# A change to a kernel

A Trainium2 kernel in raw Bass. Each change is traced through the code before it is run; then its result is given, and at the end why.

## The inputs

From the reference program:

~~~python
D_MODEL = 1024
BATCH = 1
SEQ = 512
DEPTH = 2
GRID_W = 64
CTX_LEN = 256
N_MIXERS = 3
DN_ALPHA = (2 * DEPTH) ** 0.25
DN_BETA = (8 * DEPTH) ** -0.25
LN_EPS = 1e-5
RK_HEAD = 64
RK_HEADS = D_MODEL // RK_HEAD
RK_DECAY_LORA = 64
RK_ICLR_LORA = 64
RK_GATE_LORA = 128
RK_DECAY_SCALE = math.exp(-0.5)
RK_GN_EPS = 64e-5
POOL_WINDOWS = (2, 4, 8, 16)
POOL_GROUP = D_MODEL // len(POOL_WINDOWS)
GDN_HEAD = 128
GDN_HEADS = D_MODEL // GDN_HEAD
GDN_CONV = 4
GDN_CHUNK = 64
GDN_NORM_EPS = 1e-6
GDN_IN = 4 * D_MODEL + 4 * GDN_HEADS
D_FF = 2816
N_EXPERTS = 8
TOP_K = 2
D_FF_EXPERT = 1408
N_RWKV_LAYERS = len(range(0, DEPTH, N_MIXERS))
N_POOL_LAYERS = len(range(1, DEPTH, N_MIXERS))
N_GDN_LAYERS = len(range(2, DEPTH, N_MIXERS))
N_DENSE_LAYERS = len(range(0, DEPTH, 2))
N_MOE_LAYERS = len(range(1, DEPTH, 2))
DEPTH_2 = 1
HEAD_DIM = 64
MIX_WIDTH = D_MODEL
WIDTH_A = MIX_WIDTH // 2
WIDTH_B = MIX_WIDTH - WIDTH_A
N_HEADS_A = WIDTH_A // HEAD_DIM
CONV_WIDTH = 3
def setup_inputs(seed=0):
    out = dict(first_inputs(seed))
    for name, value in second_inputs(seed + 1).items():
        if name != "x":
            out[name + "_2"] = value
    return out
def setup_inputs(seed=0):
    import zlib
    import numpy as np
    out = dict(_drawn_inputs(seed))
    spreads = {}
    factors = {'ctx': 5.675,
     'c_ctx': 5.844,
     'rk_w1': 3.408,
     'rk_w2': 3.507,
     'rk_k_k': 6.218,
     'rk_lnx_g': 3.09,
     'rk_lnx_b': 8.0,
     'moe_router_b': 5.662,
     'norm1_g_2': 3.198,
     'q_norm_a_2': 8.0,
     'k_norm_a_2': 8.0,
     'q_norm_b_2': 8.0,
     'k_norm_b_2': 8.0,
     'lambda_q1_2': 3.799,
     'lambda_k1_2': 3.555,
     'lambda_q2_2': 4.277,
     'lambda_k2_2': 3.64,
     'conv_b_2': 5.056}
    for name, (base, spread) in spreads.items():
        noise = np.random.default_rng([zlib.crc32(name.encode()), seed]).standard_normal(out[name].shape)
        drawn = base * np.exp(spread * noise) if base else spread * noise
        out[name] = jnp.asarray(drawn.astype(out[name].dtype))
    for name, factor in factors.items():
        out[name] = (out[name] * factor).astype(out[name].dtype)
    return out
~~~

## The kernel

This version passes the check below. Parts that the changes do not touch are left out, as marked.

~~~python
from contextlib import ExitStack
import numpy as np
from concourse import mybir
from concourse.bass import AP, IndirectOffsetOnAxis, ds
F32 = mybir.dt.float32
I32 = mybir.dt.int32
F32R = mybir.dt.float32r
ALU = mybir.AluOpType
ACT = mybir.ActivationFunctionType
AX = mybir.AxisListType.X
P = 128
D = 1024
KT = D // P
SEQ = 512
# ... lines 15 to 20 left out
NE = 8
FE = 1408
ET = FE // P
TT = SEQ // P
# ... lines 25 to 35 left out
NCH = TOK // CH
CCH = CTX // CH
SLOTS = 3
SLOT = FT * P
# ... lines 40 to 58 left out
class Marks:
# ... lines 60 to 62 left out
    def at(self, name, it=0):
        return it * len(self.names) + self.names.index(name) + (1 + self.first)
# ... lines 65 to 72 left out
class Ring:
    def __init__(self, nc, ctx):
        with nc.sbuf_tensor("w_ring_parts", [P, SLOTS * SLOT], F32R) as self.parts:
            pass
        self.all = ctx.enter_context(nc.sbuf_tensor("w_ring", [P, SLOTS * SLOT], F32))
        self.buf = [self.all[:, s * SLOT:(s + 1) * SLOT] for s in range(SLOTS)]
# ... lines 79 to 97 left out
        self.nc, self.ring, self.width = nc, ring, width
# ... lines 99 to 109 left out
        ring = self.ring
# ... lines 111 to 134 left out
        self.nc, self.ring, self.name, self.UP = kernel.nc, kernel.ring, name, up
# ... lines 136 to 147 left out
        before = item - 2
# ... lines 149 to 161 left out
    def up(self, pe, ps, n, hi, lo, entered=None):
        ring, s, w_hi, w_lo = self.ring, n % SLOTS, self.hi[n % 2], self.lo[n % 2]
# ... lines 164 to 176 left out
        ring, n = self.ring, self.UP + c
# ... lines 178 to 199 left out
class Entry:
    def __init__(self, kernel, ctx, name, src, own, gamma, beta, layer, scale, shift, SQ, R, H, HH=None, HL=None):
# ... lines 202 to 211 left out
        self.dve_m = kernel.marks(name + "_dve", (["s01", "s23", "s03"] + [f"c{k}" for k in range(KT)] if center else
                                                  ["q7", "q6", "s67", "q5", "s57"]) + ["by"] + ["scaled"] * center + ["plus", "rec"]
# ... lines 214 to 219 left out
    def tensor(self, pe, idle=None):
        ps, src, SQ, mean = self.k.ps, self.src, self.SQ, self.k.con("mean")
        if self.center:
            for x, part in enumerate((src[:, 6, :], src[:, 7, :], SQ[:, 2, :], SQ[:, 0, :])):
# ... lines 224 to 227 left out
                last = pe.matmul(ps[:, 6, :], mean, part, start=(x == 0), stop=(x == 3))
# ... lines 229 to 236 left out
        self.k.keep_warm(pe, *(idle or (5, 7 if self.center else 9)))
    def scalar_sums(self, act, weights):
        S, dve_m, act_m = self.nc.scalar, self.dve_m, self.act_m
# ... lines 240 to 249 left out
        S, dve_m, act_m = self.nc.scalar, self.dve_m, self.act_m
# ... lines 251 to 262 left out
    def vector_sums(self, dve, weights):
        V, SQ, R, src, own, dve_m, act_m, ps = (self.nc.vector, self.SQ, self.R, self.src, self.own, self.dve_m, self.act_m, self.k.ps)
# ... lines 265 to 287 left out
        V.reciprocal(R[:, :], R[:, :]).then_inc(*dve_m.did("rec"))
        dve.wait_ge(dve_m.sem, dve_m.at("rec"))
# ... lines 290 to 306 left out
class Norm:
    def __init__(self, kernel, src, gamma, beta, layer, scale, shift, SQ, R):
# ... lines 309 to 311 left out
        self.pe_m, self.act_m, self.dve_m, self.pool_m = (Marks(sem, names, at) for sem, names, at in zip(kernel.norm_sems, (
            ["mean", "var"], [f"q{k}" for k in tiles] + ["root"] + [f"x{k}" for k in tiles],
            ["s01", "s23", "s03"] + [f"c{k}" for k in tiles] + ["rec"] + [f"n{k}" for k in tiles] + [f"h{k}" for k in tiles],
# ... lines 315 to 319 left out
    def tensor(self, pe, idle):
        ps, src, SQ, mean = self.k.ps, self.src, self.SQ, self.k.con("mean")
        for x, part in enumerate((src[:, 6, :], src[:, 7, :], SQ[:, 2, :], SQ[:, 0, :])):
# ... lines 323 to 326 left out
            last = pe.matmul(ps[:, 6, :], mean, part, start=(x == 0), stop=(x == 3))
# ... lines 328 to 332 left out
        self.k.keep_warm(pe, 5, idle)
    def scalar(self, act, weights):
        S, src, dve_m, act_m = self.nc.scalar, self.src, self.dve_m, self.act_m
# ... lines 336 to 345 left out
    def vector(self, dve, weights):
        V, src, SQ, R, ps, dve_m, act_m = self.nc.vector, self.src, self.SQ, self.R, self.k.ps, self.dve_m, self.act_m
# ... lines 348 to 356 left out
        V.reciprocal(R[:, :], R[:, :]).then_inc(*dve_m.did("rec"))
        dve.wait_ge(dve_m.sem, dve_m.at("rec"))
# ... lines 359 to 382 left out
def project(pe, ring, ps, n, m_tiles, k_tiles, moving, width=BANK, between=None):
# ... lines 384 to 393 left out
class Kernel:
    def __init__(self, nc, A):
        self.nc, self.A = nc, A
        self.ctx = ExitStack()
        self.held = []
    def sb(self, ctx, name, *shape):
        return ctx.enter_context(self.nc.sbuf_tensor("sb_" + name, [P, *shape], F32))
    def right(self, ctx, name):
        return ctx.enter_context(self.nc.sbuf_tensor("sb_" + name, [P, KT, SEQ], F32, side="right"))
    def before(self, name, *shape):
        with self.nc.sbuf_tensor(f"sb_{name}", [P, *shape], F32) as early:
            pass
        return early
    def shared(self, ctx, name, *shape):
        with self.nc.sbuf_tensor(f"sb_{name}", [P, *shape], F32) as whole:
            pass
        return whole, ctx.enter_context(self.nc.sbuf_tensor(f"sb_{name}_rest", [P, *shape], F32R))
    def marks(self, name, names, first=0):
        return Marks(self.sem(name), names, first)
    def sem(self, name):
        sem = self.nc.alloc_semaphore(name=name)
        self.held.append(sem)
# ... lines 416 to 426 left out
    def keep_warm(self, pe, bank, products):
        for _ in range(products):
            pe.matmul(self.ps[:, bank, :], self.con("ones"), self.cst[:, 0:BANK], start=True, stop=True)
# ... lines 430 to 439 left out
            self.ps = ctx.enter_context(nc.psum_tensor("ps", [P, 8, BANK], F32))
# ... lines 441 to 460 left out
    def rwkv(self):
        YG = xr = self.B0
        with ExitStack() as mix:
# ... lines 464 to 466 left out
            s_wr = [self.sem(f"w_r_in{i}") for i in range(KT // 2)]
            with ExitStack() as parts:
                XKL, XVL, XVH = (parts.enter_context(self.nc.sbuf_tensor(f"sb_{n}", [P, KT, TOK], F32R)) for n in ("xk_lo", "xv_lo", "xv_hi"))
            with ExitStack() as xs:
                xk, xv = self.sb(xs, "xk", KT, TOK), self.sb(xs, "xv", KT, TOK)
                h, xx = self.sb(xs, "h", KT, TOK), self.sb(xs, "xx", KT, TOK)
                self.opening(h, xx, xk, xv, xr, TW, TA, TG, s_wr, KV1, s_kst, XKL, XVL, XVH)
            self.pairs(TW, TA, TG, YG, xr, s_wr, s_kst)
        self.give_back()
    def opening(self, h, xx, xk, xv, xr, TW, TA, TG, s_wr, KV1, s_kst, XKL, XVL, XVH):
        nc, A, ring, ps, mod = self.nc, self.A, self.ring, self.ps, self.mod
        S, V, G = nc.scalar, nc.vector, nc.gpsimd
# ... lines 479 to 485 left out
        dve_m = self.marks("mix_dve", [f"{q}{k}" for q in ("xw", "xa", "xk") for k in range(KT)] + ["xg"]
                           + [f"xv{k}" for k in range(KT)] + ["xr"])
# ... lines 488 to 495 left out
        raw = [ring.all[:, 2 * b * CHUNK:(2 * b + 1) * CHUNK] for b in range(2)]
        w_lo = [ring.parts[:, 2 * b * CHUNK:(2 * b + 1) * CHUNK] for b in range(2)]
        w_hi = [ring.parts[:, (2 * b + 1) * CHUNK:(2 * b + 2) * CHUNK] for b in range(2)]
        with ExitStack() as st:
# ... lines 500 to 513 left out
            with nc.Block() as block:
                @block.sync
                def _(sp):
# ... lines 517 to 534 left out
                    for i in range(NR):
                        sp.wait_ge(s_kd, KT - 1 + i // 2)
                        sp.wait_ge(s_vd, KT - 1 + i // 2)
                        sp.dma_start(ring.all[:, i * CHUNK:(i + 1) * CHUNK], A["w_r"][i]).then_inc(s_wr[i], 16)
                @block.tensor
                def _(pe):
# ... lines 541 to 583 left out
                    for k in range(KT):
                        last = lora(2, k, xr, ((0, SEQ),))
# ... lines 586 to 605 left out
                def _(act):
# ... lines 607 to 626 left out
                    def features(m):
                        for k in range(KT):
                            act.wait_ge(dve_m.sem, dve_m.at(f"x{'kv'[m]}{k}") if m == 0 else dve_m.at("xr"))
# ... lines 630 to 664 left out
                def _(pool):
# ... lines 666 to 680 left out
                    pool.wait_ge(dve_m.sem, dve_m.at("xr"))
# ... lines 682 to 686 left out
                def _(dve):
# ... lines 688 to 733 left out
                    for k in range(KT):
                        last = mix(5, xr, k, CTX)
# ... lines 736 to 741 left out
                    for k in range(KT):
                        last = mix(0, xr, k, CTX)
                    last.then_inc(*dve_m.did("xr"))
                    for k in range(KT):
                        rest_of(1, k)
                    for c in range(KT):
# ... lines 748 to 750 left out
                            dve.wait_ge(s_kst[b], (c // 2) * 16)
                        if c in SUM_AT:
                            at = 16 + 4 * SUM_AT[c]
                            V.tensor_tensor(mod[:, 0, at:at + 16, 0],
                                            ps[:, 4 * b + 2, HALF:HALF + 32].rearrange("p (a b) -> p a b", b=2)[:, :, 0],
                                            self.col("adab", at, 16), ALU.add).then_inc(s_mod, 1)
                        V.tensor_copy(KV[b][:, 1, :].rearrange("p (a n) -> p a n", a=2),
                                      ps[:, 4 * b + 2:4 * b + 4, 0:HALF]).then_inc(s_v, 1)
                        if c + 2 < KT and c not in SCALE_AT:
                            weights(c + 2)
                        for turn, cb in enumerate(SCALE_AT.get(c, ())):
                            if turn == 1:
                                weights(c + 2)
                            if cb == 4:
                                dve.wait_ge(s_vd, 4)
                            for kt in range(KT):
                                n = 2 * cb + kt // 4
                                if kt % 4 == 0:
                                    dve.wait_ge(s_aw[n % 3], 16 * (n // 3 + 1))
                                w, scale = AW[n % 3][:, kt % 4 * BANK:kt % 4 * BANK + BANK], self.cs[:, 0, kt, 0:1]
                                if kt == 0:
                                    V.tensor_scalar(ACC[cb % 4], w, scale, None, ALU.mult).then_inc(s_acc, 1)
                                else:
                                    dve.wait_ge(s_acc, KT * cb + kt)
                                    V.scalar_tensor_tensor(out=ACC[cb % 4], in0=w, scalar=scale, in1=ACC[cb % 4], op0=ALU.mult,
                                                           op1=ALU.add).then_inc(s_acc, 1)
                    dve.wait_ge(s_mod, 4)
                    V.tensor_scalar(mod[:, 0, 32:40, 0], mod[:, 0, 32:40, 0], 1.0, None, ALU.add)
    def pairs(self, TW, TA, TG, YG, xr, s_wr, s_kst):
        nc, A, ring, ps = self.nc, self.A, self.ring, self.ps
        V, S, G = nc.vector, nc.scalar, nc.gpsimd
        N, QUADS = KT, NCH // 4
        NG, LAST, H6, MASKS = N * QUADS, 4, TOK // 2, 12
        FRONT = ("score", "trans", "first", "X", "T", "turn")
# ... lines 785 to 790 stand in the diff
            if d == 0:
                return n * CH
            return (CCH - 1 - n) * CH if n < CCH else (NCH - 1 - (n - CCH)) * CH
# ... lines 794 to 800 stand in the diff
        def front(g):
            p, q = divmod(g, QUADS)
            return p, [4 * q + i for i in range(4)]
        def quad(g):
            p, cur = front(g) if g < NG else (None, [])
            pp, prev = front(g - 1) if g else (None, [])
            out = []
            for i in range(4):
                out += [(p, f"score{n}") for n in cur[i:i + 1]]
                out += [(p, f"trans{n}") for n in cur[i:i + 1 - i % 2]]
                if i in (1, 2):
                    out += [(pp, f"{'WU'[i - 1]}{n}") for n in prev[0:1]]
            out += [(p, f"first{n}") for n in cur]
            links = []
            for n in prev:
                links += [[(pp, f"{x}{n}")] for x in "WU"] * (n % 4 > 0)
                links += [[(pp, f"Y{n}")] * lat(n) + [(pp, f"Z{n}")] * (n < NCH - 1)]
            turns = []
            if links:
                out += links.pop(0)
            for lev in range(LAST + 1):
                for head in "XT":
                    for n in cur:
                        out.append((p, f"{head}{lev}.{n}"))
                        if turns and (head == "X" or n % 4):
                            out.append(turns.pop(0))
                        if head == "T" and lev < LAST:
                            turns.append((p, f"turn{lev}.{n}"))
                    if links:
                        out += links.pop(0)
# ... lines 831 to 841 stand in the diff
            ready = [("feature", p + 1, x) for x in main] if p + 1 < N else []
            ended = [("output", p - 1, x) for x in outs] if p else []
            mixed, rest = [], ready[cut:]
            for k, x in enumerate(ended):
                mixed.append(x)
                if x[2][0] in "APG" and rest and k < outs.index("Drec0"):
                    mixed += rest[:1]
                    rest = rest[1:]
            early, after = [("feature", p, x) for x in late] + ready[:cut], mixed + rest
            ends = [sum(len(quad(QUADS * p + j)) for j in range(q + 1)) for q in range(QUADS)]
            quiet = set()
            for q in range(QUADS):
                start = ends[q - 1] if q else 0
                quiet |= {i for i in range(start, ends[q]) if rec[i][1].rstrip("0123456789.") in FRONT[:3]} | set(range(ends[q] - 6, ends[q]))
# ... lines 856 to 861 stand in the diff
                        continue
                    while done[at] < len(side) and (done[at] < due and (side[done[at]][2][0] != "G" or i not in quiet)
                                                    or done[at] and side[done[at]][2] in ("Aw0", "Aw1", "Aa0", "Aa1")
                                                    and side[done[at] - 1][2] == "P" + side[done[at]][2][1:]):
                        plan.append(side[done[at]])
                        done[at] += 1
                plan.append(("rec", *x))
            assert done == [len(early), len(after)]
        plan += [("rec", *x) for x in quad(NG)] + [("output", N - 1, x) for x in outs]
        fronts = [x for kind, p, x in plan if kind == "rec" and p == 0 and x.rstrip("0123456789.") in FRONT]
        links = [x for kind, p, x in plan if kind == "rec" and p == 0 and x not in fronts]
        def following(names, table):
            return [y + x[len(x.rstrip("0123456789.")):] for x in names for y in table.get(x.rstrip("0123456789."), ())]
        pe_f = self.marks("front_pe", [x for x in fronts if x.rstrip("0123456789.") in ("score", "trans", "X", "T")])
        pe_c = self.marks("chain_pe", links)
        act_f = self.marks("front_act", following(fronts, {"trans": ["tr"], "T": ["t"]}))
        act_c = self.marks("chain_act", following(links, {"W": ["W"], "U": ["U"], "Y": ["Y"]}))
        dve_f = self.marks("front_dve", following(fronts, {"score": ["LK"], "first": ["first"], "X": ["x"], "turn": ["turn"]}))
        dve_c = self.marks("chain_dve", [f"z{x[1:]}" for x in links if x[0] == "Z"])
        pool_f = self.marks("front_pool", following(fronts, {"score": ["I", "firstT"]}))
        feats = main + late
        f_pe, f_act, f_dve, f_pool = (self.marks("feat_" + e, [x[1:] for x in feats if x[0] == c])
                                      for e, c in (("pe", "P"), ("act", "A"), ("dve", "D"), ("pool", "G")))
        o_pe, o_act, o_dve, o_pool = (self.marks("out_" + e, [x[1:] for x in outs if x[0] == c])
                                      for e, c in (("pe", "P"), ("act", "A"), ("dve", "D"), ("pool", "G")))
        s_scan, s_mask, s_omka, s_diag = self.sem("scan_in"), self.sem("masks_in"), self.sem("one_minus_ka"), self.sem("masks_with_diagonal")
        s_kw, s_v, s_r2 = ([self.sem(f"{q}_in{u}") for u in range(2)] for q in ("k_w", "v", "r"))
        s_r, s_re, s_rst = self.sem("r_summed"), self.sem("r_copied"), [self.sem(f"r_stored{i}") for i in range(4)]
        with ExitStack() as st:
            k2, r2, kq = self.sb(st, "k", 2, TOK), self.sb(st, "r", 2, SEQ), self.sb(st, "kq", TOK)
            kk, t1 = self.sb(st, "kk", TOK), self.sb(st, "t1", TOK)
            a, cs = self.sb(st, "a", 2, TOK), self.sb(st, "cs", 2, TOK)
            V2, BON, GT = self.sb(st, "v", 2, TOK), self.sb(st, "bon", 2, SEQ), self.sb(st, "g", 2, SEQ)
# ... lines 895 to 898 left out
            PE2, OMKA = self.sb(st, "pend", 2, 2, NCH), self.sb(st, "omka", N)
            Y, YS, W2 = self.sb(st, "Y", 2, SEQ), self.sb(st, "ysum", 2, SEQ), self.sb(st, "w_pair", 2, 5 * P)
            Zb, Us = self.sb(st, "Z", 2, 2, CH), self.sb(st, "Us", 2, CH)
            mC, mL, mT = self.sb(st, "mask_score", 2, 4, CH), self.sb(st, "mask_level", 6, 2, CH), self.sb(st, "mask_turned", 2, CH)
            RB = self.sb(st, "r_rows", 4, SEQ)
            id2, scan = self.sb(st, "id_twice", CH), self.sb(st, "scan_steps", TOK)
            TB, Ws, Xs = self.sb(st, "tb", 2, 4, 2, 2, CH), self.sb(st, "ws", 2, CH), self.sb(st, "xs", 4, 2, CH)
            LK = ring.all[:, 0:8 * 512].rearrange("p (s i d o n) -> p s i d o n", s=2, i=4, d=2, o=4)
            TR = ring.all[:, 8 * 512:12 * 512].rearrange("p (s i d o n) -> p s i d o n", s=2, i=4, d=2, o=2)
            VT = ring.all[:, 12 * 512:12 * 512 + 2 * TOK].rearrange("p (u c n) -> p u c n", u=2, c=NCH)
            heads = (slice(0, CH), slice(CH, P))
            pair0 = COLS["pair"][0]
            def par(i, p):
                return self.par[:, pair0 + 9 * p + i:pair0 + 9 * p + i + 1]
            def split(x):
                head = x.rstrip("0123456789.")
                rest = x[len(head):].split(".")
                return head, int(rest[-1]), int(rest[0])
            def place(p, n):
                return (QUADS * p + n // 4) % 2, n % 4
            def halves(x):
                return x.rearrange("p (a b) -> p a b", a=2)
            def turned(tokens, h):
                return ps[tokens, 4, :].rearrange("p (o h n) -> p o h n", o=4, h=2)[:, :, h, :]
            with nc.Block() as block:
                @block.sync
                def _(sp):
                    def block(name, hh, n):
                        return A["consts"][hh, CONST[name][0]:CONST[name][1]].rearrange("p (a n) -> p a n", n=P)[:, 0:n, hh]
                    def loads(p):
                        u, kv = p % 2, A["kv_rows"][p]
                        sp.wait_ge(s_kst[u], 16 * (p // 2 + 1))
                        sp.dma_start(k2[:, u, :], kv[:, 0:TOK]).then_inc(s_kw[u], 16)
# ... lines 932 to 938 stand in the diff
                    for hh in heads:
                        for o in (0, 2):
                            for d in range(2):
                                sp.dma_start(mC[hh, d, o:o + 2, :], block("mK", hh, 4)[:, 2 * d:2 * d + 2, :]).then_inc(s_mask, 16)
                        sp.dma_start(mL[hh, :, :, :].rearrange("p l d n -> p (l d) n"), block("mL", hh, 12)).then_inc(s_mask, 16)
                        sp.dma_start(id2[hh, :], A["consts"][hh, hh]).then_inc(s_mask, 16)
                    r_load(0)
                    loads(1)
                    r_load(1)
                    for p in range(2, N):
                        sp.wait_ge(f_pool.sem, f_pool.at("coefin", p - 2))
                        sp.wait_ge(f_pe.sem, f_pe.at("g", p - 2))
                        sp.wait_ge(f_dve.sem, f_dve.at("bonus", p - 2))
                        sp.wait_ge(f_pe.sem, f_pe.at("v", p - 2))
                        loads(p)
                        r_load(p)
                    sp.wait_ge(pe_c.sem, pe_c.at(f"Y{NCH - 1}", N - 1))
                    self.first_weights(sp, A["w_o"], 2 * KT * P)
                @block.gpsimd
                def _(pool):
                    def feature(x, p):
                        u = p % 2
                        k, r, ex, sg, Pi, v = k2[:, u, :], r2[:, u, :], EX[:, p % 3], SG[:, u], PI[:, u], V2[:, u, :]
                        def act(name):
                            pool.wait_ge(f_act.sem, f_act.at(name, p))
                        def own(name):
                            pool.wait_ge(f_pool.sem, f_pool.at(name, p))
                        if x == "kq":
                            pool.wait_ge(s_kw[u], 32 * (p // 2 + 1))
                            if p:
                                pool.wait_ge(f_dve.sem, f_dve.at("kkn", p - 1))
                            return G.tensor_scalar(kq[:, :], k, par(4, p), None, ALU.mult)
                        if x == "ex0":
# ... lines 972 to 1031 left out
                    for kind, p, x in plan:
                        if kind == "receptance":
                            continue
                        if kind == "feature":
                            if x[0] == "G":
                                feature(x[1:], p).then_inc(*f_pool.did(x[1:]))
                            continue
                        if kind == "output":
                            if x[0] == "G":
                                output(x[1:], p).then_inc(*o_pool.did(x[1:]))
                            continue
# ... lines 1043 to 1056 left out
                def _(pe):
                    def feature(x, p):
# ... lines 1059 to 1082 left out
                            act("a1")
                            act("sq")
                            return both(self.con("hsum"), t1)
                        if x == "g":
                            act("root")
                            if p >= 2:
                                pe.wait_ge(o_dve.sem, o_dve.at("yc", p - 2))
                            return pe.matmul(ps[:, 6, :], W[:, 4 * P:5 * P], TG[:, :], start=True, stop=True)
                        if x == "v":
                            pe.wait_ge(s_v[u], 16 * (p // 2 + 1))
                            act("g")
                            if p >= 2:
                                pe.wait_ge(o_act.sem, o_act.at("root", p - 2))
                            for c in range(NCH // 2):
                                last = pe.transpose(ps[:, 6 + c // 3, c % 3 * P:(c % 3 + 1) * P], V2[:, u, c * P:(c + 1) * P],
                                                    self.con("id"))
                            return last
                        if p >= 2:
                            pe.wait_ge(o_act.sem, o_act.at("root", p - 2))
                        act("v")
                        pe.wait_ge(f_pool.sem, f_pool.at("coefin", p))
                        return pe.matmul(ps[:, 7, :], self.con("hsum"), t1[:, 0:SEQ], start=True, stop=True)
                    def output(x, p):
                        if x == "mean":
                            pe.wait_ge(o_pool.sem, o_pool.at("y", p))
                            if p + 2 < N + 1 and p + 1 < N:
                                pe.wait_ge(f_act.sem, f_act.at("v", p + 1))
                                if p + 2 < N:
                                    pe.wait_ge(f_act.sem, f_act.at("root", p + 2))
                            return pe.matmul(ps[:, 6, :], self.con("hmean"), YS[:, 0, :], start=True, stop=True)
                        pe.wait_ge(o_act.sem, o_act.at("sq", p))
                        if p + 1 < N:
                            pe.wait_ge(f_dve.sem, f_dve.at("bonus", p + 1))
# ... lines 1116 to 1130 stand in the diff
                                feature(x[1:], p).then_inc(*f_pe.did(x[1:]))
                            continue
                        if kind == "output":
                            if x[0] == "P":
                                output(x[1:], p).then_inc(*o_pe.did(x[1:]))
                                if p == N - 1 and x == "Pvar":
                                    self.keep_warm(pe, 3, 7)
                            continue
                        head, n, lev = split(x)
                        if head in ("first", "turn"):
                            continue
                        s, i = place(p, n)
                        u = p % 2
                        M, tr, tb, x2 = LK[:, s, i], [TR[:, s, i ^ d, d] for d in range(2)], TB[:, s, i], Xs[:, i]
                        FA, FB, FK, FR = EX[:, p % 3], SG[:, u], PI[:, u], FR2[:, u]
                        ident = self.con("id")
                        def at(d):
# ... lines 1148 to 1158 stand in the diff
                            elif p:
                                pe.wait_ge(act_f.sem, act_f.at(f"t{LAST}.{n + 8}", p - 1))
                            for d in range(2):
                                for o, w in ((0, FB), (2, FK)):
                                    for hh in heads:
                                        to = 256 * d + o * CH
                                        src, out = FA[hh, d, at(d)], ps[hh, i, to:to + CH]
                                        if lat(n):
                                            r = FR[hh, d, chunk_at(n, d) - CTX:chunk_at(n, d) - CTX + CH]
                                            src = AP(src.tensor, src.offset, [src.ap[0], (r.offset - src.offset, 2), (1, CH)])
                                            out = ps[hh, i, to:to + P].rearrange("p (o n) -> p o n", o=2)
                                        last = pe.matmul(out, w[hh, d, at(d)], src, start=True, stop=True)
                        elif head == "trans":
                            if n:
                                pe.wait_ge(act_f.sem, act_f.at(f"tr{n - 2}", p))
                            elif p:
                                pe.wait_ge(act_f.sem, act_f.at(f"tr{NCH - 2}", p - 1))
                            if n == 0 and p:
                                pe.wait_ge(act_c.sem, act_c.at(f"Y{7}", p - 1))
                            if n == 4 and p:
                                pe.wait_ge(act_c.sem, act_c.at(f"Y{NCH - 1}", p - 1))
                            for d in range(2):
                                first = min(chunk_at(n, d), chunk_at(n + 1, d))
                                for o, w in enumerate((FK, FB)):
                                    to = (2 * d + o) * P
                                    last = pe.transpose(ps[:, 4, to:to + P], w[:, d, first:first + P], ident)
                        elif head == "X":
                            if lev:
                                pe.wait_ge(act_f.sem, act_f.at(f"t{lev - 1}.{n}", p))
                            else:
                                pe.wait_ge(dve_f.sem, dve_f.at(f"first{n}", p))
                            for d in range(2):
                                for hh in heads:
                                    last = pe.matmul(ps[hh, i, d * CH:(d + 1) * CH], M[hh, d, 0, :], tb[hh, d, 0, :],
                                                     start=True, stop=True)
                        elif head == "T":
                            pe.wait_ge(dve_f.sem, dve_f.at(f"x{lev}.{n}", p))
                            if lev:
                                pe.wait_ge(dve_f.sem, dve_f.at(f"turn{lev - 1}.{n}", p))
# ... lines 1198 to 1249 left out
                def _(act):
                    def feature(x, p):
# ... lines 1252 to 1254 left out
                        if x in ("w0", "w1", "a0", "a1"):
# ... lines 1256 to 1262 left out
                            return S.activation(halves(dst), ps[:, 6:8, 0:H6], ACT.Sigmoid, bias=par("wa".index(x[0]) * 2 + d, p))
# ... lines 1264 to 1271 left out
                                act.wait_ge(f_pool.sem, f_pool.at("A", p - 1))
# ... lines 1273 to 1286 left out
                            return S.activation(GT[:, u], ps[:, 6, :], ACT.Copy)
                        if x == "Pe":
                            act.wait_ge(f_act.sem, f_act.at("P1", p))
                            if p >= 2:
                                act.wait_ge(dve_c.sem, dve_c.at(f"z{NCH - 2}", p - 2))
                            S.activation(PE2[:, u, 0, :], cs[:, 0, :].rearrange("p (c t) -> p c t", t=CH)[:, :, CH - 1], ACT.Copy)
                            return S.activation(PE2[:, u, 1, :], cs[:, 1, :].rearrange("p (c t) -> p c t", t=CH)[:, :, 0], ACT.Copy)
                        if x == "v":
                            pe("v")
                            if p >= 2:
                                act.wait_ge(pe_c.sem, pe_c.at(f"Y{NCH - 1}", p - 2))
                            for parity, tokens in enumerate(heads):
                                for side, hh in enumerate(heads):
                                    last = S.activation(
                                        VT[hh, u, :, :].rearrange("p (g c q) n -> p g c q n", g=2, c=3, q=2)[:, :, :, parity, :],
                                        ps[tokens, 6:8, 0:3 * P].rearrange("p g (c h n) -> p g c h n", c=3, h=2)[:, :, :, side, :],
                                        ACT.Copy)
                            return last
                        d = int(x[-1])
                        act.wait_ge(f_pool.sem, f_pool.at(("ex0", "in1")[d], p))
                        if x.startswith("Px"):
                            return S.activation(EX[:, p % 3, d, :], EX[:, p % 3, d, :], ACT.Exp, scale=-DECAY)
                        if x.startswith("Pi"):
                            return S.activation(PI[:, u, d, :], cs[:, d, :], ACT.Exp, scale=DECAY)
                        act.wait_ge(f_act.sem, f_act.at(f"Pi{d}", p))
                        return S.activation(cs[:, d, :], cs[:, d, :], ACT.Exp, scale=-DECAY)
                    def output(x, p):
                        if x == "sq":
                            act.wait_ge(o_dve.sem, o_dve.at("yc", p))
                            return S.activation(YS[:, 0, :], YS[:, 1, :], ACT.Square)
                        if x == "root":
                            act.wait_ge(o_pe.sem, o_pe.at("var", p))
                            return S.activation(YS[:, 0, :], ps[:, 7, :], ACT.Sqrt, bias=self.tiny[:, 1:2])
                        act.wait_ge(o_pool.sem, o_pool.at("yn", p))
# ... lines 1321 to 1332 stand in the diff
                                feature(x[1:], p).then_inc(*f_act.did(x[1:]))
                            continue
                        if kind == "output":
                            if x[0] == "A":
                                output(x[1:], p).then_inc(*o_act.did(x[1:]))
                            continue
                        head, n, lev = split(x)
                        s, i = place(p, n)
                        if head == "trans":
                            act.wait_ge(pe_f.sem, pe_f.at(x, p))
                            for b, tokens in enumerate(heads):
                                for h, hh in enumerate(heads):
                                    last = S.activation(TR[hh, s, i + b].rearrange("p d o n -> p (d o) n"), turned(tokens, h), ACT.Copy)
                            last.then_inc(*act_f.did(f"tr{n}"))
                        elif head == "T":
                            act.wait_ge(pe_f.sem, pe_f.at(x, p))
                            S.activation(TB[:, s, i, :, int(lev == LAST), :], ps[:, i, 256:384].rearrange("p (d n) -> p d n", d=2),
                                         ACT.Copy).then_inc(*act_f.did("t" + x[1:]))
                        elif head == "W":
                            act.wait_ge(pe_c.sem, pe_c.at(x, p))
                            S.activation(Ws[:, :, :].rearrange("p d n -> p (d n)"), ps[:, 5, 0:P],
                                         ACT.Copy).then_inc(*act_c.did(x))
                        elif head == "U":
                            act.wait_ge(pe_c.sem, pe_c.at(x, p))
                            S.activation(Us[:, :, :].rearrange("p d n -> p (d n)"), ps[:, 5, 256:384], ACT.Copy,
                                         scale=-1.0).then_inc(*act_c.did(x))
                        elif head == "Y":
                            act.wait_ge(pe_c.sem, pe_c.at(x, p))
                            if n == CCH and p:
                                act.wait_ge(o_pool.sem, o_pool.at("y", p - 1))
                            to, step = chunk_at(n, 0) - CTX, SEQ + chunk_at(n, 1) - chunk_at(n, 0)
                            y = Y[:, 0, to:to + CH]
                            dst = AP(y.tensor, y.offset, [y.ap[0], (step, 2), (1, CH)])
                            S.activation(dst, ps[:, 4, 0:P].rearrange("p (d n) -> p d n", d=2),
                                         ACT.Copy).then_inc(*act_c.did(x))
                @block.vector
                def _(dve):
                    def feature(x, p):
# ... lines 1371 to 1383 left out
                        if x.startswith("rec"):
# ... lines 1385 to 1404 left out
                    for kind, p, x in plan:
                        if kind == "receptance":
                            continue
                        if kind == "feature":
                            if x[0] == "D":
                                feature(x[1:], p).then_inc(*f_dve.did(x[1:]))
                            continue
                        if kind == "output":
                            if x[0] == "D":
                                output(x[1:], p).then_inc(*o_dve.did(x[1:]))
                            continue
# ... lines 1416 to 1434 left out
                        elif head == "turn":
# ... lines 1436 to 1449 left out
        ring = self.ring
# ... lines 1451 to 1467 left out
    def residual_block(self, name, src, n, m_tiles, k_tiles, moving, layer, gate, alpha, load_x, split):
        nc, ring, ps, X = self.nc, self.ring, self.ps, self.X
# ... lines 1470 to 1474 left out
        with nc.Block() as block:
# ... lines 1476 to 1486 left out
            def _(pe):
                if split:
                    self.keep_warm(pe, 5, 4)
# ... lines 1490 to 1493 left out
                if name == "wout":
                    self.keep_warm(pe, 6, 2)
# ... lines 1496 to 1553 left out
        nc, A, ring, ps, H, X, mod = self.nc, self.A, self.ring, self.ps, self.H, self.X, self.mod
        S, V = nc.scalar, nc.vector
# ... lines 1556 to 1704 left out
        nc, ring, ps, X, T = self.nc, self.ring, self.ps, self.X, self.T
        V, S = nc.vector, nc.scalar
# ... lines 1707 to 1809 left out
    def experts(self):
        nc, A, ring, ps, H = self.nc, self.A, self.ring, self.ps, self.H
# ... lines 1812 to 1814 left out
        route = self.marks("router_dve", ["number", "flat", "lg", "gt", "eq", "eqlow", "beats", "rank", "first", "sel", "second", "max", "shift",
# ... lines 1816 to 1818 left out
                                          "num", "den", "rec", "gate", "ga0", "ga1", "gb0", "gates"])
        s_exp, s_number, s_lt = self.sem("router_exp"), self.sem("row_numbers"), self.sem("logits_turned")
        V, S = nc.vector, nc.scalar
# ... lines 1822 to 1842 left out
        with ExitStack() as st:
# ... lines 1844 to 1849 left out
            with nc.sbuf_tensor("sb_moe_w_first", [P, SLOT], F32):
# ... lines 1851 to 1855 left out
            spare = TT * NE * NE
            cmp, eq = (YO[:, i * spare:(i + 1) * spare].rearrange("p (t a b) -> p t a b", t=TT, a=NE) for i in range(2))
            pick = YO[:, 2 * spare:2 * spare + TT * P].rearrange("p (t n) -> p t n", t=TT)
# ... lines 1859 to 1874 left out
            with nc.Block() as block:
# ... lines 1876 to 1917 left out
                def _(pe):
# ... lines 1919 to 1936 left out
                    self.keep_warm(pe, 5, 3)
# ... lines 1938 to 1965 left out
                    self.keep_warm(pe, 4, 2)
# ... lines 1967 to 1974 left out
                    self.keep_warm(pe, 4, 2)
# ... lines 1976 to 2066 left out
                def _(dve):
# ... lines 2068 to 2176 left out
                    V.reciprocal(mx[:, :, 1:2], mx[:, :, 1:2]).then_inc(*did("rec"))
                    mine("rec")
# ... lines 2179 to 2232 left out
    def collect(self):
        nc, A, ps, T, X = self.nc, self.A, self.ps, self.T, self.X
        V, S = nc.vector, nc.scalar
# ... lines 2236 to 2239 left out
        with nc.Block() as block:
# ... lines 2241 to 2251 left out
            def _(pe):
                self.keep_warm(pe, 7, 8)
# ... lines 2254 to 2261 left out
                self.keep_warm(pe, 0, 4)
# ... lines 2263 to 2279 left out
        nc, A, ring, ps, X, T, H, mod = self.nc, self.A, self.ring, self.ps, self.X, self.T, self.H, self.mod
        V, S = nc.vector, nc.scalar
# ... lines 2282 to 2294 left out
    def qkv(self, QK, VV, lam, NORM, s_g):
        nc, A, ring, ps, H = self.nc, self.A, self.ring, self.ps, self.H
        V, S = nc.vector, nc.scalar
        NV = 4
        s_vo, s_sq, s_sum, s_root, s_rec = (self.sem(f"qkv_{q}") for q in ("vout", "sq", "sums", "root", "rec"))
# ... lines 2300 to 2305 left out
        with nc.sbuf_tensor("sb_qkv_hh", [P, KT, SEQ], F32R, side="right") as HH:
            with nc.sbuf_tensor("sb_qkv_hl", [P, KT, SEQ], F32R, side="right") as HL:
                pass
        self.T, self.B0 = self.right(self.t, "t_more"), self.right(self.b, "b0_more")
        with ExitStack() as st:
# ... lines 2311 to 2315 left out
            with nc.Block() as block:
                @block.sync
                def _(sp):
# ... lines 2319 to 2335 left out
                    self.first_bias(sp, ring.all[:, 0:3 * GW].rearrange("p (a b) -> p a b", a=3), s_g, 0, GW)
                @block.tensor
                def _(pe):
# ... lines 2339 to 2342 left out
                    def values(c, tiles):
# ... lines 2344 to 2388 left out
                    values(NQ, range(TT)).then_inc(ring.used[NQ % SLOTS], 1)
# ... lines 2390 to 2394 left out
                    values(NQ + 1, range(TT)).then_inc(ring.used[(NQ + 1) % SLOTS], 1)
# ... lines 2396 to 2399 left out
                    values(NQ + 2, range(TT)).then_inc(ring.used[(NQ + 2) % SLOTS], 1)
# ... lines 2401 to 2404 left out
                    values(NQ + 3, (0, 1))
                    spreads(4)
                    values(NQ + 3, (2, 3)).then_inc(ring.used[(NQ + 3) % SLOTS], 1)
# ... lines 2408 to 2465 left out
    def heads(self, QK, VV, lam, O, s_g):
        nc, ps = self.nc, self.ps
        V, S, G = nc.vector, nc.scalar, nc.gpsimd
# ... lines 2469 to 2476 left out
        for n in steps:
# ... lines 2478 to 2486 left out
            dve_names += [f"rec{t6}.{x}" for x in range(2)] * ((kind6, q6) == (1, 3))
            dve_names += [f"rec{t7}.{x}" for x in range(2, 4)] * ((kind7, q7) == (1, 3))
            dve_names += [f"obn{t7}", f"obg{t7}"] * ((kind7, q7) == (1, 3))
            if kind == 0 and q < 2 and t + 1 < TT:
                pool_names.append(f"q{t + 1}.{1 - q}")
# ... lines 2492 to 2494 left out
        with ExitStack() as st:
            def spare(buf, at, *shape):
# ... lines 2497 to 2499 left out
            GT2 = (spare(self.ring.all, 0, 3, GW), self.sb(st, "gt", 3, GW))
            QR = spare(self.ring.all, 3 * GW, 2 * TT, SEQ)
            PT, SC = spare(flat, 0, 4, SEQ), spare(flat, 4 * SEQ, 4, SEQ)
# ... lines 2503 to 2505 left out
            def last_of(t, kind):
                return units.index((t, kind, TT - 1))
            with nc.Block() as block:
# ... lines 2509 to 2519 left out
                def _(pool):
# ... lines 2521 to 2525 left out
                    for n in steps:
# ... lines 2527 to 2529 left out
                        if t1 is None:
                            continue
# ... lines 2532 to 2543 left out
                def _(pe):
                    for n in steps:
# ... lines 2546 to 2570 left out
                        if t3 is not None:
# ... lines 2572 to 2577 left out
                            for k in range(TT):
                                if kind3:
                                    last = pe.matmul(ps[:, OUTB, q3 * P:(q3 + 1) * P], VV[:, 1, k, t3 * P:(t3 + 1) * P],
                                                     PT[:, 2 * (j % 2), k * P:(k + 1) * P], start=(k == 0), stop=(k == TT - 1))
                                    continue
# ... lines 2583 to 2591 left out
                    self.keep_warm(pe, 4, 3)
# ... lines 2593 to 2623 left out
                def _(dve):
# ... lines 2625 to 2630 left out
                    def inverse(t, at):
                        for x in at:
                            w = slice(x * P, (x + 1) * P)
                            V.reciprocal(R[:, w], R[:, w]).then_inc(*dve_m.did(f"rec{t}.{x}"))
                    for n in steps:
# ... lines 2636 to 2665 left out
                        if (kind7, q7) == (1, 3):
                            inverse(t7, (2, 3))
                            dve.wait_ge(dve_m.sem, dve_m.at(f"rec{t7}.3"))
# ... lines 2669 to 2677 left out
        nc, A, ring, ps, X, H, mod = self.nc, self.A, self.ring, self.ps, self.X, self.H, self.mod
        V, S = nc.vector, nc.scalar
# ... lines 2680 to 2799 left out
def _constants():
# ... lines 2801 to 2817 left out
    for m in LEVELS:
        low = same & (a // (2 * m) == b // (2 * m)) & (a % (2 * m) >= m) & (b % (2 * m) < m)
        lv.append(np.stack([low * -1.0, low.T * -1.0], 1))
# ... lines 2821 to 2910 left out
def scratch(nc):
    return {n: nc.dram_tensor(n, s, F32).ap() for n, s in (
        ("bias_rows", (12, 1024)), ("kv_rows", (KT + 1, P, 2 * TOK)), ("r_rows", (KT + 1, P, SEQ)),
# ... lines 2914 to 2919 left out
    A = {n: nc.dram_tensor(n, a.shape, mybir.dt.from_np(a.dtype), kind="ExternalInput").ap()
         for n, a in arrays.items()}
# ... lines 2922 to 2927 left out
~~~

## The check

Each version is built for the chip and then run in the instruction-level simulator with its race detector on. The run must end, and the outputs must be finite and agree with the reference within bounds. A version can fail by a data race, a semaphore race, a deadlock, NaN or inf, wrong values, a read of memory that it has not written, or a refusal by the build. The simulator fills memory that was never written with NaN and refuses most reads of bytes that still belong to an earlier tile. The race detector takes semaphore waits and drains, with what follows from them, as order. Queue order serves between TensorE's matmuls and transposes, except in the row-tile case below; on another engine it does not order a compute instruction's write after an earlier compute instruction's read, whatever the distance. It also counts as data races, when nothing orders them, two engines on one PSUM bank and 32-partition quadrant, reads included; two matmuls from different row tiles of one tiling mode into one bank and quadrant; and two Pool instructions in which different Q7 cores both read or both write the same 16 partitions, the cores being counted from each operand's start partition. A wait on an engine's compute instruction covers its earlier compute instructions. Most reads of SBUF or PSUM bytes last written under another tensor's name are refused, padding included.

## Change 1, to the kernel above

~~~diff
--- before.py
+++ after.py
@@ -785,6 +785,7 @@
         SC_CUTS = ((0, 256), (256, 512), (512, 768))
         REC_CUTS = tuple((a, a + P) for a in range(0, TOK, P))
         OUT_CUTS = tuple((a, a + P) for a in range(0, SEQ, P))
+        FIRST = (0, 1, 4, 5, 6, 7, 2, 3)
         def lat(n):
             return n >= CCH
         def chunk_at(n, d):
@@ -794,7 +795,7 @@
         main = ["Pw0", "Aw0", "-", "Pw1", "Aw1", "Dscan0.0", "Gkq", "Pa0", "Aa0", "Dscan0.1", "Pa1", "Aa1", "Dscan0.2", "Gex0",
                 "Asq", "Dscan1.0", "Pnorm", "Dscan1.1", "Aroot", "Dscan1.2", "Gex1", "Drec0", "Gin1", "Drec1", "Drec2",
                 "Drec3", "Drec4", "Drec5", "Dkkn", "APx0", "APi0", "APx1", "APi1", "AP0", "Gkka", "AP1", "APe", "GA", "Pg",
-                "Ag", "Pv", "Av", "GB", "Akd0", "Akd1", "Ark", "Gkdk", "GK", "GR", "Gkds", "Gcoefin"]
+                "Ag", "GB", "Akd0", "Akd1", "Ark", "Gkdk", "GK", "GR", "Gkds", "Gcoefin", "Pv", "Av"]
         late = ["Pcoef", "Dbonus"]
         outs = ["Gy", "Pmean", "Dyc", "Asq", "Pvar", "Aroot", "Drec0", "Drec1", "Drec2", "Drec3", "Gyn", "Aaff", "Gbonus",
                 "Gated"]
@@ -831,11 +832,14 @@
             return out
         plan, turn = [], 0
         for x in main:
-            if x in ("Pw0", "Pw1", "Pa0", "Pa1", "Pnorm", "Pg"):
-                for n in range(turn, turn + 1 + (x in ("Pnorm", "Pg"))):
-                    plan.append(("receptance", 0, n))
-                turn = n + 1
-            plan.append(("feature", 0, x))
+            n = {"Pw0": 2, "Pw1": 1, "Pa0": 1, "Pa1": 1, "Pnorm": 1, "Pg": 9, "Gkds": 6}.get(x, 0)
+            plan += [("receptance", 0, divmod(j, 4)) for j in range(turn, turn + n)]
+            turn += n
+            if x[1:2] != "v":
+                plan.append(("feature", 0, x))
+        values = [("feature", 0, x) for x in main if x[1:2] == "v"]
+        spare = [("receptance", 0, divmod(j, 4)) for j in range(turn, 4 * 6)] + values + [
+            ("receptance", 0, divmod(j, 4)) for j in range(4 * 6, 4 * N)]
         for p in range(N):
             rec = [x for q in range(QUADS) for x in quad(QUADS * p + q)]
             cut = main.index("Gin1") + 1
@@ -856,6 +860,11 @@
             first, turn, stop = 4, ends[0], len(rec) - 16
             done = [0, 0]
             for i, x in enumerate(rec):
+                if p == 0 and i % 2 == 0 and spare:
+                    plan.append(spare.pop(0))
+                if spare:
+                    plan.append(("rec", *x))
+                    continue
                 for at, (side, lo, hi) in enumerate(((early, first, turn - 8), (after, turn, stop))):
                     due = len(side) * min(max(i - lo, 0), hi - lo) // (hi - lo)
                     if at and done[0] < len(early):
@@ -932,7 +941,8 @@
                         sp.dma_start(W2[:, u, :], A["w_pair"][p]).then_inc(s_kw[u], 16)
                         sp.dma_start(V2[:, u, :], kv[:, TOK:2 * TOK]).then_inc(s_v[u], 16)
                     def r_load(p):
-                        sp.wait_ge(s_rst[p % 4], 16 * (p // 4 + 1))
+                        j = FIRST.index(p)
+                        sp.wait_ge(s_rst[j % 4], 16 * (j // 4 + 1))
                         sp.dma_start(r2[:, p % 2, :], A["r_rows"][p]).then_inc(s_r2[p % 2], 16)
                     loads(0)
                     sp.dma_start(scan[:, :], A["consts"][:, CONST["scan"][0]:CONST["scan"][1]]).then_inc(s_scan, 16)
@@ -1116,15 +1126,18 @@
                         return pe.matmul(ps[:, 7, :], self.con("hmean"), YS[:, 0, :], start=True, stop=True)
                     for kind, p, x in plan:
                         if kind == "receptance":
-                            w = ring.all[:, 2 * KT * P * (x // 2):2 * KT * P * (x // 2 + 1)]
-                            if x % 2 == 0:
-                                pe.wait_ge(s_wr[x // 2], 16)
-                            if x >= 6:
-                                pe.wait_ge(s_re, x - 5)
-                            for k in range(KT):
-                                last = pe.matmul(ps[:, x % 6, :], w[:, (2 * k + x % 2) * P:(2 * k + x % 2 + 1) * P], xr[:, k, :],
+                            j, part = x
+                            m = FIRST[j]
+                            w = ring.all[:, 2 * KT * P * (m // 2):2 * KT * P * (m // 2 + 1)]
+                            if part == 0:
+                                pe.wait_ge(s_wr[m // 2], 16)
+                                if j > 5:
+                                    pe.wait_ge(s_re, j)
+                            for k in range(2 * part, 2 * part + 2):
+                                last = pe.matmul(ps[:, min(j, 5), :], w[:, (2 * k + m % 2) * P:(2 * k + m % 2 + 1) * P], xr[:, k, :],
                                                  start=(k == 0), stop=(k == KT - 1))
-                            last.then_inc(s_r, 1)
+                            if part == 3:
+                                last.then_inc(s_r, 1)
                             continue
                         if kind == "feature":
                             if x[0] == "P":
@@ -1148,11 +1161,10 @@
                             return slice(chunk_at(n, d), chunk_at(n, d) + CH)
                         if head == "score":
                             if n == 0:
-                                pe.wait_ge(s_re, KT)
-                                if p == 0:
-                                    self.keep_warm(pe, 3, 10)
+                                pe.wait_ge(s_re, 4 if p == 0 else KT)
                                 pe.wait_ge(f_pool.sem, f_pool.at("K", p))
                             if n == CCH:
+                                pe.wait_ge(s_re, KT)
                                 pe.wait_ge(f_pool.sem, f_pool.at("R", p))
                             if n >= 4:
                                 pe.wait_ge(act_f.sem, act_f.at(f"t{LAST}.{n - 4}", p))
@@ -1321,12 +1333,15 @@
                         return S.activation(YS[:, 1, :], YS[:, 0, :], ACT.Identity, bias=par(8, p), scale=par(7, p))
                     for kind, p, x in plan:
                         if kind == "receptance":
-                            act.wait_ge(s_r, x + 1)
-                            if x >= 4:
-                                act.wait_ge(s_rst[x % 4], 16)
-                            S.activation(RB[:, x % 4, :], ps[:, x % 6, :], ACT.Copy).then_inc(s_re, 1)
-                            act.wait_ge(s_re, x + 1)
-                            act.dma_start(A["r_rows"][x], RB[:, x % 4, :]).then_inc(s_rst[x % 4], 16)
+                            j, part = x
+                            if part < 3:
+                                continue
+                            act.wait_ge(s_r, j + 1)
+                            if j >= 4:
+                                act.wait_ge(s_rst[j % 4], 16)
+                            S.activation(RB[:, j % 4, :], ps[:, min(j, 5), :], ACT.Copy).then_inc(s_re, 1)
+                            act.wait_ge(s_re, j + 1)
+                            act.dma_start(A["r_rows"][FIRST[j]], RB[:, j % 4, :]).then_inc(s_rst[j % 4], 16)
                             continue
                         if kind == "feature":
                             if x[0] == "A":
~~~

### Trace

1. The hunks in order.
 - New `FIRST = (0, 1, 4, 5, 6, 7, 2, 3)`, the order of the receptance tiles.
 - `main`: `Pv`, `Av` move behind `Gcoefin`.
 - `plan`: receptances become quarters `(j, part)`. Pair 0's values and the remaining quarters go to `spare`.
 - The rec loop of p = 0 pops one spare entry at each even i and holds the side features back until `spare` is empty.
 - `r_load`: waits on `s_rst[j % 4]` with j = `FIRST.index(p)`.
 - PE receptance: weights of m = `FIRST[j]`, PSUM bank `min(j, 5)`, and a wait on `s_re` only for j > 5.
 - Score: `s_re` at 4 for p = 0, n = 0, then `KT` at n == `CCH`. The warm-up is removed.
 - ACT receptance: reads bank `min(j, 5)`, writes `RB` slot j % 4, stores to `r_rows[FIRST[j]]`.

2. Plan by hand. The counts are 2+1+1+1+1+9+6 = 21, so quarters 0 to 20 precede the recurrence: tiles j = 0..4 whole and j = 5 part 0. `Pg` brings quarters 6 to 14 (j = 1 and 2 end there). `Gkds` brings 15 to 20, so j = 3 ends at quarter 15 and j = 4 at quarter 19. `spare` is then j = 5 parts 1 to 3, `Pv`, `Av`, j = 6 parts 0 to 3 and j = 7 parts 0 to 3, 13 entries popped at i = 0, 2, ..., 24. Rec of quad 0 starts score0 (i=0), trans0 (1), score1 (2), score2 (3), trans2 (4), score3 (5), first0..3 (6 to 9), X0.n (10 to 13). It has no chain link, and its length is 6+4+20+20+16 = 66, so every receptance ends inside quad 0.

3. Are the weights in `ring` overwritten before use? Each pair of tiles m holds 2048 columns. `LK` s=0 is columns 0..2047 (m 0, 1), s=1 is 2048..4095 (m 2, 3), `TR` is 4096..6143 (m 4, 5), `VT` is 6144..7679 (m 6, 7).
 - Quad 0 writes `LK` s=0 after the scores, when j = 0, 1 are finished.
 - `TR` is written after trans0, when j = 2, 3 (m 4, 5) are finished on PE.
 - `VT` is written by `Av`, whose `Pv` follows j = 5 part 3 (m 7).
 - s=1 is first needed at score4, behind j = 7 (m 3) at i = 24.
 PE's program-order completion, which the Trainium skill's TensorE page states for matmuls, makes a wait on the later PE instruction cover these reads. The order in `FIRST` is consistent with the aliasing.

4. Semaphores of stores. ACT for j ≥ 4 waits `s_rst[j % 4]` at 16 before the second store on it, so SP's wait at 16 cannot be met by a mixture. `r_load(2)` has j = 6 and waits `s_rst[2]` at 32, `r_load(3)` has j = 7 and waits `s_rst[3]` at 32, and `r_load(4)` has j = 2 and waits 16. The tile of `RB` slot j % 4 is stored before reuse. Closed by `act.wait_ge(s_rst[j % 4], 16)`.

5. Bank 5: j = 5, 6, 7 share it. `if j > 5: pe.wait_ge(s_re, j)` gives j = 6 a wait for 6 copies (0..5) and j = 7 a wait for 7. Chain links W and U use bank 5 only from quad 1, and score4 has `pe.wait_ge(s_re, KT)`. However, quad 1's first group puts score4 and trans4 before any chain link: prev[0:1] gives W0 at i = 1, after score4. Closed.

6. Banks 0 to 3: score n of quad 0 writes bank n. `pe.wait_ge(s_re, 4 if p == 0 else KT)` covers the ACT copies of j = 0..3, which read banks 0..3. Closed for those four banks.

7. Bank 4: j = 4 goes to `min(4, 5)` = 4. ACT reads it with `S.activation(RB[:, j % 4, :], ps[:, min(j, 5), :], ACT.Copy).then_inc(s_re, 1)`, which raises `s_re` to 5. The next writer is trans0: `pe.transpose(ps[:, 4, to:to + P], w[:, d, first:first + P], ident)`. Does anything make PE wait for five copies? The trans branch waits under `if n:`, under `elif p:`, and under `n == 0 and p` or `n == 4 and p`; at n = 0, p = 0 none applies. The PE stream between is j=4 part 3, j=5 part 0, j=5 part 1, score0, trans0. Parts 0 and 1 of j = 5 wait on no copy (`j > 5` is false; `s_wr[3]` is a load). Score0 waits `s_re` at 4 and Pool's `K`.

8. Could `K` carry the order indirectly? The Pool body of `K` is left out. In ACT's queue, though, the copy of j = 4 stands after `Akd0`, `Akd1`, `Ark`, because quarter 19 is inserted at `Gkds`. `K` precedes `Gkds` in Pool's order. The only later ACT results are `Av` at i = 8 and tr0, which itself waits for trans0; a wait of `K` on `Av` would be a cycle, since `Pv` is behind score0 on PE. An `r_rows` load feeding pair 0 is tile 0, whose `s_rst[0]` at 16 is met before j = 4's copy. So nothing through `K` covers the fifth copy. The suspicion stands: ACT reads all of bank 4 while the transposes write it, with no order. The Trainium skill's PSUM page counts any two engines in one bank and quadrant at once as a collision, and the overlapping bytes are a plain race as well.

9. Hang check. ACT order is j=3, j=4, tr0 (i=1), j=5 copy (i=4), tr2, `Av`. PE runs trans0 before j=5 part 3 and then trans2, which waits tr0. j = 6 part 0 at i = 10 waits six copies, and the sixth needs only `s_r` at 6 and `s_rst[1]` at 16. Score4 waits for 8 copies, and j = 7's copy is in the plan at i = 24. No cycle.

10. `Pv`/`Av` for later pairs: `mean` of pair q waits `f_act` `v` of q+1, whose features were planned one pair earlier, and `root` of q+2, which is within `ready[:cut]`. `Pv` of p waits `root` of p−2, planned ahead of most of `rest`. Banks 6, 7 keep `Pg`, `Ag`, `Pv`, `Av` in order. No fault in the printed lines.

11. Weighing. Weights under `LK`, `TR`, `VT`, bank 5 and the stores are covered. The one fault is bank 4: the first trans0 needs the fifth receptance copy, but the only count waited on is 4. It is met at the start of pair 0's recurrence, before any output, and lacks order on every schedule even where the copy happens to finish early. The forecast is a data race on PSUM bank 4; the residual doubt is only whether the run's timing exposes it to the detector.

Verdict before the run: it fails with a data race (chance of passing: 7 in 100).

### Result

The version failed with a data race.

~~~text
PsumBankConflict: PSUM bank conflict (core 0): PE WRITE(ps) and the earlier Activation READ(ps) both use PSUM bank 4, partitions 0-31, and nothing orders them: the earlier instruction is Activation instruction #84 and engine PE is only synchronized with Activation instructions through #82.
Prior Instruction I-12590 : ACT Activation wait:S[r_stored0]>=16 out=[dt.float32@sb_r_rows_set:[[2048, 128], [1, 512]]] in=[dt.float32@ps_set+2048:[[4096, 128], [1, 512]], 0, 1, 0] func=ActivationFunctionType.Copy  update:S[r_copied]++1
Current Instruction I-2474 :  PE Matmult out=[dt.float32@ps_set+2048:[[4096, 128], [1, 128]]] in=[dt.float32@sb_consts_set:[[896, 128], [1, 128]], dt.float32@sb_Pi_set:[[3072, 128], [1, 128]]] start_tensor_calc=True stop_tensor_calc=True is_transpose=True tile_size=(128, 128) tile_position=(0, 0) 
~~~

## Why change 1 failed

Another version passed the same check. Against the failing version:

~~~diff
--- before.py
+++ after.py
@@ -1161,7 +1161,7 @@
                             return slice(chunk_at(n, d), chunk_at(n, d) + CH)
                         if head == "score":
                             if n == 0:
-                                pe.wait_ge(s_re, 4 if p == 0 else KT)
+                                pe.wait_ge(s_re, 5 if p == 0 else KT)
                                 pe.wait_ge(f_pool.sem, f_pool.at("K", p))
                             if n == CCH:
                                 pe.wait_ge(s_re, KT)
~~~

For p = 0 the changed score branch waits `pe.wait_ge(s_re, 4 if p == 0 else KT)`, so only the copies of j = 0..3 are covered. Receptance j = 4 lies in bank `min(4, 5)` = 4. Its last quarter, 19, comes in the batch 15..20 at `Gkds`, before the recurrence. ACT then reads the whole bank.

After score0, PE runs trans0, whose first transpose writes `ps[:, 4, to:to + P]`. None of its printed waits applies at n = 0, p = 0. The message names this pair: I-12590, marked as j = 4 by `S[r_stored0]>=16`, and I-2474, transposing `sb_Pi`, both at `ps+2048`, which is 4 × 512. ACT's read is #84, and PE is synchronized only through #82.

The passing kernel held score0 until `s_re` reached `KT`, covering all eight copies. The repair waits for 5, which includes the copy of j = 4. That is a real cure.

The deciding rule is in the check and the message: two engines on one PSUM bank and 32-partition quadrant need an order. The Trainium skill's PSUM page agrees. On a chip, overlap would raise `PSUM_COLLISION`, and the transposes could overwrite unread values in the same bytes, so a chip is exposed to harm too (not run).

The trace in hindsight. Step 7 decided it: bank 4, five copies needed, four waited for. Step 8 rightly placed the copy after `Ark`, but the body of `K` is left out; the message confirms that no indirect order reached #84.

Step 8 is false in "The only later ACT results are `Av` at i = 8 and tr0": the copy of j = 5 at i = 4 and tr2 also follow, as step 9 itself lists. Each needs PE work after trans0, so the conclusion stands.

The result settles the doubt about detection. The passing version supports the closures in steps 3 to 6, 9 and 10 under the simulator only.

To carry over. When a full wait on PSUM evacuations is lowered to a partial count, list every bank that PE writes before the next full wait, transposes included, and check that the count, or another wait ahead of the write, covers the last reader of each.
